# A change to a kernel

A Trainium2 kernel in Tile for eight cores. Each change is traced through the code before it is run; then its result is given, and at the end why.

## The inputs

From the reference program:

~~~python
D_MODEL = 2048
BATCH = 1
SEQ = 512
DEPTH = 1
CONV_WIDTH = D_MODEL // 2
CONV_KERNEL = 31
ATTN_WIDTH = D_MODEL - CONV_WIDTH
N_HEADS = 16
HEAD_DIM = ATTN_WIDTH // N_HEADS
MIX_WIDTH = CONV_WIDTH + ATTN_WIDTH
DILATED_PATTERNS = ((128, 1), (512, 4), (2048, 16))
SPLITS = (CONV_WIDTH, CONV_WIDTH, CONV_WIDTH, ATTN_WIDTH, ATTN_WIDTH, ATTN_WIDTH, ATTN_WIDTH)
IN_WIDTH = sum(SPLITS)
SPLIT_POINTS = tuple(int(i) for i in np.cumsum(SPLITS)[:-1])
RMS_EPS = 1e-6
LN_EPS = 1e-5
MASK_VALUE = -1e30
kernel_name = "hybrid_conformer_conv_dilated_attn"
_drawn_inputs = setup_float32
def setup_float32(seed: int = 0) -> dict:
    key = jax.random.key(0)
    ks = jax.random.split(key, 13)
    f32 = jnp.float32
    nrm = lambda k, shape, scale: jax.random.normal(k, shape, f32) * scale
    return {
        "x": nrm(ks[0], (BATCH, SEQ, D_MODEL), 1.0),
        "norm_g": 1.0 + nrm(ks[1], (DEPTH, D_MODEL), 0.02),
        "w_in": nrm(ks[2], (DEPTH, D_MODEL, IN_WIDTH), D_MODEL ** -0.5),
        "conv_w": nrm(ks[3], (DEPTH, CONV_KERNEL, CONV_WIDTH), CONV_KERNEL ** -0.5),
        "conv_b": nrm(ks[4], (DEPTH, CONV_WIDTH), 0.01),
        "conv_norm_g": 1.0 + nrm(ks[5], (DEPTH, CONV_WIDTH), 0.02),
        "conv_norm_b": nrm(ks[6], (DEPTH, CONV_WIDTH), 0.01),
        "conv_pw_w": nrm(ks[7], (DEPTH, CONV_WIDTH, CONV_WIDTH), CONV_WIDTH ** -0.5),
        "conv_pw_b": nrm(ks[8], (DEPTH, CONV_WIDTH), 0.01),
        "q_norm_g": 1.0 + nrm(ks[9], (DEPTH, HEAD_DIM), 0.02),
        "k_norm_g": 1.0 + nrm(ks[10], (DEPTH, HEAD_DIM), 0.02),
        "w_out": nrm(ks[11], (DEPTH, MIX_WIDTH, D_MODEL), MIX_WIDTH ** -0.5),
    }
def setup_float32(seed=0):
    import zlib
    import numpy as np
    out = dict(_drawn_inputs(seed))
    spreads = {}
    factors = {'norm_g': 6.809,
     'conv_b': 36.335,
     'conv_norm_g': 33.959,
     'conv_norm_b': 64.0,
     'conv_pw_b': 52.396,
     'q_norm_g': 8.0,
     'k_norm_g': 8.0}
    for name, (base, spread) in spreads.items():
        noise = np.random.default_rng([zlib.crc32(name.encode()), seed]).standard_normal(out[name].shape)
        drawn = base * np.exp(spread * noise) if base else spread * noise
        out[name] = jnp.asarray(drawn.astype(out[name].dtype))
    for name, factor in factors.items():
        out[name] = (out[name] * factor).astype(out[name].dtype)
    return out
def setup_inputs():
    return {k: jnp.asarray(v).astype(jnp.bfloat16) for k, v in setup_float32(0).items()}
~~~

## The kernel

This version passes the check below. Lines that stand in the diff are not repeated here, as marked.

~~~python
import ml_dtypes
import numpy as np
from concourse import mybir
import concourse.bass as bass
from concourse.kernels.custom_comms.operand import get_peer_info
from concourse.libnrt import PhysicalAddress, logical_to_physical_core_id
BF = mybir.dt.bfloat16
F32 = mybir.dt.float32
# ... lines 9 to 14 stand in the diff
        "x": (None, None, all8),
        "norm_g": (None, all8),
        "conv_w": (None, None, all8),
        "conv_b": (None, all8),
        "w_out": (None, None, all8),
    }
def _mask_table():
    i = np.arange(128)[:, None]
    xx = np.arange(512)[None, :]
    d = i + 384 - xx
    c = ((d >= 0) & (d <= 128)).astype(np.float64)
    c += (d >= 0) & (d % 4 == 0)
    c += (d >= 0) & (d % 16 == 0)
    return np.where(c > 0, -np.log(np.maximum(c, 1.0)), 1e30).astype(np.float32)
def _const_table():
    p = np.arange(128)
    ident = (p[:, None] == p[None, :]).astype(np.float32)
    rep32 = (p[:, None] % 32 == np.arange(32)[None, :]).astype(np.float32)
    return np.concatenate([ident, rep32], axis=1)
def kernel(tc, ins, outs):
    nc = tc.nc
    x = ins["x"][0]
    w_in = ins["w_in"][0].rearrange("(r k p) (s c) -> p k r s c", k=2, p=128, s=7)
    out = outs[0][0]
# ... lines 39 to 51 stand in the diff
            return inst
        h_all = [[T([128, 8, 256], BF, f"h_all{kt}{th}") for th in range(2)] for kt in range(2)]
        ss_all = T([128, 8, 4], F32, "ss_all")
        c_all = T([128, 8, 64], BF, "c_all")
        sga_all = T([128, 8, 64], BF, "sga_all")
        yb_all = [T([128, 8, 128], BF, f"yb_all{b}") for b in range(4)]
        ya_all = [T([128, 4, 8, 64], BF, f"ya_all{i}") for i in range(2)]
        o_all = [h_all[0][0], h_all[0][1], h_all[1][0], h_all[1][1]]
        shared = [t[:] for t in (*h_all[0], *h_all[1], ss_all, c_all, sga_all, *yb_all, *ya_all)]
        x_t = T([128, 4, 256], BF, "x_t")
        ident = T([128, 128], BF, "ident")
        identf_t = T([128, 160], F32, "identf_t")
        stage_g = T([2, 128], BF, "stage_g")
        stage_c = T([32, 128], BF, "stage_c")
        stage = T([32, 128], BF, "stage")
        g2 = T([128, 2, 64], BF, "g2")
        w_val, w_glu, w_bg, w_ag = (T([128, 2, 8, 128], BF, f"w_{n}") for n in ("val", "glu", "bg", "ag"))
        w_qkv = T([128, 2, 8, 384], BF, "w_qkv")
        w_pw = T([128, 8, 1024], BF, "w_pw")
        w_o = T([128, 16, 256], BF, "w_o")
        mask = T([128, 512], F32, "mask")
        warm = T([128, 512], BF, "warm")
        nc.vector.memset(warm[:], 0.0)
        neghalf = T([128, 8], F32, "neghalf")
        nc.vector.memset(neghalf[:], -0.5)
        with tc.collective(replica_groups=GROUPS, shared_outs=shared, sems=18) as cc, tc.manual_schedule():
            sem_i = [0]
            def bcast(dst, src, **kw):
                s = cc.sems[sem_i[0]]
                sem_i[0] += 1
                inc = cc.remote_dma_broadcast_einops(dst, src, remote_sem=s, **kw)
                cc.wait_inc(s, inc, acquire=[dst])
            nc.sync.dma_start(out=ident[:], in_=ident_d[:, :])
            pid = nc.sync.partition_id()
            for hf in range(2):
                nc.scalar.dma_start(out=x_t[:, 2 * hf:2 * hf + 2, :],
                                    in_=x[hf * 256:(hf + 1) * 256, :].rearrange("(t p) c -> p t c", p=128))
            nc.scalar.dma_start(out=stage_g[:], in_=ins["norm_g"][0].rearrange("(r c) -> r c", c=128))
            act_first = T([128, 8], F32, "act_first")
            nc.scalar.activation(act_first[:], neghalf[:], ACT.Tanh)
            nc.vector.memset(stage_c[:], 0.0)
            onesk = T([128, 128], BF, "onesk")
            nc.vector.memset(onesk[:], 1.0 / 1024.0)
            up = T([128, 546], BF, "up")
            nc.vector.memset(up[:, 0:32], 0.0)
            nc.vector.memset(up[:, 544:546], 0.0)
            def load_w(dst, s, kt, dep=None):
                i = nc.sync.dma_start(out=dst, in_=w_in[:, kt, :, s, bass.ds(pid * 128, 128)])
                if dep is not None:
                    after(i, dep)
                return i
            load_w(w_val[:, 0], 0, 0)
            load_w(w_glu[:, 0], 1, 0)
            nc.sync.dma_start(out=identf_t[:], in_=consts_d[:, :])
            identf = identf_t[:, 0:128]
            rep32 = identf_t[:, 128:160]
            nc.sync.dma_start(out=stage_c[0:31, :], in_=ins["conv_w"][0])
            row = 0
            rows = {}
            for nm, n in (("conv_norm_g", 8), ("conv_norm_b", 8), ("conv_pw_b", 8), ("conv_b", 1)):
                nc.sync.dma_start(out=stage[row:row + n, :], in_=ins[nm][0].rearrange("(r c) -> r c", c=128))
                rows[nm] = (row, row + n)
                row += n
            nrow = row
# ... lines 116 to 131 stand in the diff
            def h_evict(kt, th, eng):
                h_ = hs[kt, th] = T([128, 256], BF, f"hs{kt}{th}")
                if eng == "v":
                    i = nc.vector.tensor_scalar(h_[:], hps[kt, th][:], gv[:, kt:kt + 1], None, ALU.mult)
                else:
                    i = nc.scalar.activation(h_[:], hps[kt, th][:], ACT.Identity, scale=gv[:, kt:kt + 1])
                return i
            def h_send(kt, th):
                bcast(h_all[kt][th][:], hs[kt, th][:], repeat="R p t -> S p R t")
                return cc.last_trigger
            transp(0, 0)
            nc.tensor.matmul(gps[:], stage_g[:], ident[0:2, 0:2], start=True, stop=True)
            nc.vector.tensor_copy(gv[:], gps[:])
            transp(0, 1)
            h_evict(0, 0, "v")
            h_send(0, 0)
            e01 = h_evict(0, 1, "s")
            h_send(0, 1)
            load_w(w_bg[:, 0], 6, 0, e01)
            load_w(w_ag[:, 0], 2, 0)
            transp(1, 0)
            transp(1, 1)
            ssp = T([128, 4], F32, "ssp")
            junk = T([128, 256], F32, "junk")
            for t in range(4):
                nc.scalar.activation(junk[:], x_t[:, t, :], ACT.Square, accum_out=ssp[:, t:t + 1])
            bcast(ss_all[:], ssp[:], repeat="R p t -> S p R t")
            warmup(7)
            def proj(z, w, kt, ths=(0, 1), rs=range(8)):
                i = None
                for th in ths:
                    for r in rs:
                        i = nc.tensor.matmul(z[:, th * 256:(th + 1) * 256], w[:, kt, r, :], h_all[kt][th][:, r, :],
# ... lines 165 to 174 stand in the diff
                                 skip_group_check=True)
            after(h_evict(1, 0, "v"), m0)
            h_send(1, 0)
            e11 = h_evict(1, 1, "v")
# ... lines 179 to 189 stand in the diff
            proj(z_glu, w_glu, 0, (1,))
            msx = T([128, 4], F32, "msx")
            nc.vector.tensor_reduce(msx[:], ss_all[:].rearrange("p r t -> p t r"), mybir.AxisListType.X, ALU.add)
            nc.vector.tensor_scalar(msx[:], msx[:], 1.0 / 2048.0, 1e-6, ALU.mult, ALU.add)
            rstd = T([128, 4], F32, "rstd")
# ... lines 195 to 208 stand in the diff
                                     start=True, stop=True)
            cw = T([128, 32], F32, "cw")
            nc.vector.tensor_copy(cw[:], cwp[:].rearrange("p g j -> p (g j)"))
            proj(z_bg, w_bg, 0)
# ... lines 213 to 219 stand in the diff
            nc.scalar.activation(rbc[:], rps[:], ACT.Copy)
            dw = T([128, 32, 32], BF, "dw")
            nc.vector.tensor_tensor(dw[:], cw[:].unsqueeze(2).broadcast_to([128, 32, 32]),
# ... lines 223 to 467 stand in the diff
                pa_of = lambda r: PhysicalAddress.from_phys(
                    logical_to_physical_core_id(arm.logical - rank + r, arm.node_id_4), node_id=arm.node_id_4)
# ... lines 470 to 479 stand in the diff
~~~

## The check

Each version is built for the chip and then run in the instruction-level simulator with its race detector on. The run must end, and the outputs must be finite and agree with the reference within bounds. A version can fail by a data race, a semaphore race, a deadlock, NaN or inf, wrong values, a read of memory that it has not written, or a refusal by the build. The simulator fills memory that was never written with NaN and refuses most reads of bytes that still belong to an earlier tile. Tile gives a tile its slot at its first write; tiles of one tag take their slots in the order in which the code first writes them, while other ready work may be reordered; a deadlock over slots is found when the kernel is built. The race detector takes semaphore waits and drains, with what follows from them, as order. Queue order serves between TensorE's matmuls and transposes, except in the row-tile case below; on another engine it does not order a compute instruction's write after an earlier compute instruction's read, whatever the distance. It also counts as data races, when nothing orders them, two engines on one PSUM bank and 32-partition quadrant, reads included; two matmuls from different row tiles of one tiling mode into one bank and quadrant; and two Pool instructions in which different Q7 cores both read or both write the same 16 partitions, the cores being counted from each operand's start partition. A wait on an engine's compute instruction covers its earlier compute instructions. Most reads of SBUF or PSUM bytes last written under another tensor's name are refused, padding included.

## Change 1, to the kernel above

~~~diff
--- before.py
+++ after.py
@@ -9,6 +9,23 @@
 ACT = mybir.ActivationFunctionType
 ALU = mybir.AluOpType
 GROUPS = [list(range(8))]
+FINAL = [2, 3, 0, 1]
+ORDER = (
+    "glu1:P: val1:P: zg:D: tg:A: zv:D: up:D: us12:D: us11:A: us10:D: us23:D: us31:D: us21:D: us01:A: us22:D: us33:A: "
+    "us20:D: us13:A: us03:D: us02:D: us30:D: q10:P:4 us00:A: q00:P:5 us32:D: conv:P:6 cv:D: q20:P:7 bc_c:P: q30:P:1 "
+    "mu:P:0 q31:P: dd:D: dsq:A: q01:P: q32:P: q02:P: var:P:6 ve:D: lr:P: sq3:A: q21:P: sq0:A: red3:D: m23:D: rp3:P: "
+    "red0:D: q22:P: lrb:D: lrp:P:0 sq2:A: m20:D: l1:D: q11:P: q12:P: rp0:P: red2:D: zn3:D: m22:D: rp2:P: ag10:P: "
+    "l2:D: l3:P: ag11:P: zk3:A: zk0:A: sq1:A: red1:D: m21:D: zk2:A: zn0:D: T0:P:6 tl:A: zn2:D: T3:P:0 rp1:P: qkT3:A: "
+    "bg10:P: zk1:A: zsa:D: zn1:D: T2:P:3 qkT0:A: qkT2:A: un:D: bg11:P: zsb:D: tta:A: T1:P:0 qkT1:A: S2:P:63 pw0:P:0 "
+    "sga:D: mx20:D: mx21:D: S3:P:26 mx30:D: vt2:A: mx31:D: pw1:P: ex20:A: ex21:A: ex30:A: S1:P:73 mx10:D: mx11:D: "
+    "bc_sga:P: S0:P:26 ex10:A: mx00:D: ex11:A: rl21:D: rl30:D: mx01:D: ex01:A: pw2:P: pw3:P: rl20:D: dl21:D: rl10:D: "
+    "ex00:A: dl30:D: P30:P:7 y10:D: dl20:D: dl10:D: pt30:A: P21:P:3 y11:D: ya1:D: pt21:D: ex31:A: P20:P:2 pt20:A: "
+    "rl31:D: rl11:D: dl11:D: P10:P:6 pt10:A: P11:P:0 vt3:A: dl31:D: P31:P:7 bc_ya1:P: vt0:A: vt1:A: O2:P:3 ya0:D: "
+    "pt11:A: rl00:D: dl00:D: P00:P:2 pt31:A: bc_ya0:P: pt00:A: O1:P:6 rl01:D: dl01:D: P01:P:1 pt01:D: ttb:A: "
+    "poa21:P:5 sgb:D: yb2:D: yb1:D: bc_yb2:P: O3:P:4 yb3:D: bc_yb1:P: O0:P:0 yb0:D: poa01:P:7 poa11:P:2 bc_yb3:P: "
+    "poa20:P:5 bc_yb0:P: poa30:P:1 poa31:P:1 poa00:P:7 pob2:P:5 pob3:P:1 pob0:P:7 pob1:P:2 fin2:D: fin3:D: fin0:D: "
+    "poa10:P:2 fin1:D:"
+).split()
 def input_shard_spec():
     all8 = ("core_a", "core_b", "hbm")
     return {
@@ -39,13 +56,11 @@
     consts_d = nc.inline_tensor(_const_table(), name="consts_tab")
     ident_d = nc.inline_tensor(np.eye(128, dtype=ml_dtypes.bfloat16), name="ident_tab")
     mask_d = nc.inline_tensor(_mask_table(), name="mask_tab")
-    with tc.sbuf_pool(name="sb", bufs=1) as sb, tc.psum_pool(name="ps", bufs=4) as ps:
+    with tc.sbuf_pool(name="sb", bufs=1) as sb, tc.psum_pool(name="ps", bufs=1) as ps:
         def T(shape, dt, name):
             return sb.tile(shape, dt, name=name)
-        def PZ(shape, name):
-            return ps.tile(shape, F32, name=name, tag="z")
-        def PS(shape, name):
-            return ps.tile(shape, F32, name=name, tag="s")
+        def PK(shape, name, bank):
+            return ps.tile(shape, F32, name=name, tag=f"k{bank}")
         def after(inst, dep):
             tc.add_manual_dep(inst.ins, dep.ins.name,
                               mybir.DependencyInfo(mybir.DependencyClass.Sync, mybir.DependencyReason.DATA))
@@ -116,16 +131,16 @@
             for j, nm in enumerate(("q_norm_g", "k_norm_g")):
                 nc.sync.dma_start(out=g2[:, j, :], in_=ins[nm][0:1, :].broadcast_to([128, 64]))
             def warmup(n):
-                wp = PZ([128, 512], "wp")
+                wp = PK([128, 512], "wp", 0)
                 for i in range(n):
                     nc.tensor.matmul(wp[:], warm[:, 0:128], warm[:], start=True, stop=True)
             warmup(5)
-            gps = PS([128, 2], "gps")
+            gps = PK([128, 2], "gps", 3)
             gv = T([128, 2], F32, "gv")
             hps = {}
             hs = {}
             def transp(kt, th):
-                hp = hps[kt, th] = PS([128, 256], f"hp{kt}{th}")
+                hp = hps[kt, th] = PK([128, 256], f"hp{kt}{th}", (4, 5, 6, 7)[2 * kt + th])
                 for j in range(2):
                     nc.tensor.matmul(hp[:, j * 128:(j + 1) * 128], x_t[:, 2 * th + j, kt * 128:(kt + 1) * 128], ident[:],
                                      start=True, stop=True)
@@ -165,10 +180,10 @@
                                              start=(kt == 0 and th == 0 and r == 0), stop=(kt == 1 and r == 7),
                                              skip_group_check=True)
                 return i
-            z_val = PZ([128, 512], "z_val")
-            z_glu = PZ([128, 512], "z_glu")
-            z_bg = PZ([128, 512], "z_bg")
-            z_ag = PZ([128, 512], "z_ag")
+            z_val = PK([128, 512], "z_val", 0)
+            z_glu = PK([128, 512], "z_glu", 1)
+            z_bg = PK([128, 512], "z_bg", 2)
+            z_ag = PK([128, 512], "z_ag", 3)
             m0 = proj(z_val, w_val, 0, (0,), range(1))
             for r in range(1, 8):
                 nc.tensor.matmul(z_val[:, 0:256], w_val[:, 0, r, :], h_all[0][0][:, r, :], start=False, stop=False,
@@ -179,11 +194,11 @@
             h_send(1, 1)
             load_w(w_val[:, 1], 0, 1, e11)
             load_w(w_glu[:, 1], 1, 1)
+            for kt in range(2):
+                for sec in range(3):
+                    load_w(w_qkv[:, kt, :, sec * 128:(sec + 1) * 128], 3 + sec, kt)
             load_w(w_bg[:, 1], 6, 1)
             load_w(w_ag[:, 1], 2, 1)
-            for kt in range(2):
-                for s in range(3):
-                    load_w(w_qkv[:, kt, :, s * 128:(s + 1) * 128], 3 + s, kt)
             nc.sync.dma_start(out=mask[:], in_=mask_d[:, :])
             proj(z_glu, w_glu, 0, (0,))
             proj(z_val, w_val, 0, (1,))
@@ -195,14 +210,14 @@
             nc.gpsimd.tensor_tensor(rstd[:], msx[:], neghalf[:, 0:4], ALU.pow)
             epsx = T([128, 4], F32, "epsx")
             nc.vector.tensor_scalar(epsx[:], msx[:], 1e-6, None, ALU.mult)
-            vecs_ps = PS([128, 32], "vecs_ps")
+            vecs_ps = PK([128, 32], "vecs_ps", 6)
             nc.tensor.matmul(vecs_ps[:, 0:nrow], stage[0:nrow, :], ident[0:nrow, 0:nrow], start=True, stop=True)
             vecs = T([128, 32], F32, "vecs")
             nc.vector.tensor_copy(vecs[:, 0:nrow], vecs_ps[:, 0:nrow])
             def V(nm):
                 a, b = rows[nm]
                 return vecs[:, a:b]
-            cwp = PS([128, 4, 8], "cwp")
+            cwp = PK([128, 4, 8], "cwp", 7)
             for s in range(4):
                 for g in range(4):
                     nc.tensor.matmul(cwp[32 * s:32 * s + 32, g, :], stage_c[:, 32 * g:32 * g + 32], ident[0:32, 8 * s:8 * s + 8],
@@ -213,7 +228,7 @@
             proj(z_ag, w_ag, 0)
             rb4 = T([128, 4, 128], F32, "rb4")
             nc.vector.tensor_copy(rb4[:], rstd[:].unsqueeze(2).broadcast_to([128, 4, 128]))
-            rps = PS([128, 512], "rps")
+            rps = PK([128, 512], "rps", 5)
             for b in range(4):
                 nc.tensor.matmul(rps[:, b * 128:(b + 1) * 128], rb4[:, b, :], identf, start=True, stop=True)
             rbc = T([128, 512], F32, "rbc")
@@ -223,245 +238,253 @@
                                     rep32.unsqueeze(1).broadcast_to([128, 32, 32]), ALU.mult)
             gqk = T([128, 64], F32, "gqk")
             nc.vector.scalar_tensor_tensor(gqk[:], g2[:, 0, :], -0.125, g2[:, 1, :], ALU.mult, ALU.mult)
-            proj(z_val, w_val, 1)
-            zv = T([128, 512], F32, "zv")
-            nc.vector.tensor_tensor(zv[:], z_val[:], rbc[:], ALU.mult)
-            proj(z_glu, w_glu, 1)
-            zg = T([128, 512], F32, "zg")
-            nc.vector.tensor_tensor(zg[:], z_glu[:], rbc[:], ALU.mult)
-            tg = T([128, 512], F32, "tg")
-            nc.scalar.activation(tg[:], zg[:], ACT.Tanh, scale=0.5)
-            nc.vector.scalar_tensor_tensor(up[:, 32:544], tg[:], 1.0, zv[:], ALU.add, ALU.mult)
+            fl = lambda t: t[:].rearrange("p s t -> p (s t)")
+            bc = lambda nm: V(nm).unsqueeze(2).broadcast_to([128, 8, 64])
+            t_ = {}
+            act = nc.scalar.activation
+            dve = nc.vector
+            def copy(eng, dst, src):
+                if eng == "A":
+                    return act(dst, src, ACT.Copy)
+                return dve.tensor_copy(dst, src)
+            def SB(name, shape, dt=F32):
+                t_[name] = T(shape, dt, name)
+                return t_[name][:]
+            def PT(name, shape, bank):
+                t_[name] = PK(shape, name, bank)
+                return t_[name][:]
+            up_ = up
             us = T([128, 4, 520], BF, "us")
-            for s in range(4):
-                for g in range(4):
-                    dst, src = us[32 * s:32 * s + 32, g, :], up[32 * g:32 * g + 32, 2 + 8 * s:522 + 8 * s]
-                    if g == 3:
-                        nc.scalar.activation(dst, src, ACT.Copy)
-                    else:
-                        nc.vector.tensor_copy(dst, src)
-            def gate(z, nm):
-                zs = T([128, 512], F32, f"zs_{nm}")
-                nc.vector.tensor_tensor(zs[:], z[:], rbc[:], ALU.mult)
-                tt = T([128, 512], F32, f"tt_{nm}")
-                nc.scalar.activation(tt[:], zs[:], ACT.Tanh, scale=0.5)
-                return zs, tt
-            proj(z_bg, w_bg, 1)
-            proj(z_ag, w_ag, 1)
-            zsb, ttb = gate(z_bg, "bg")
-            zsa, tta = gate(z_ag, "ag")
-            sgb = T([128, 512], F32, "sgb")
+            vt = T([128, 4, 128], BF, "vt")
+            qkT = T([128, 2, 512], BF, "qkT")
+            yb = T([128, 512], BF, "yb")
+            ya = T([128, 8, 64], BF, "ya")
+            y1 = T([128, 8, 64], F32, "y1")
             sga = T([128, 8, 64], BF, "sga")
-            zq = [PZ([128, 384], f"zq{b}") for b in range(4)]
-            def qkv(b, kt, rs=range(8)):
-                for r in rs:
-                    nc.tensor.matmul(zq[b][:], h_all[kt][b // 2][:, r, (b % 2) * 128:(b % 2) * 128 + 128], w_qkv[:, kt, r, :],
-                                     start=(kt == 0 and r == 0), stop=(kt == 1 and r == 7))
-            qkT = T([128, 2, 512], BF, "qkT")
-            vt = T([128, 4, 128], BF, "vt")
-            zn, rps_, sps, pe, lss, dl, pps = {}, {}, {}, {}, {}, {}, {}
-            yb = T([128, 512], BF, "yb")
-            def N1(b):
-                z = zq[b]
-                sqb = T([128, 256], F32, f"sqb{b}")
-                nc.scalar.activation(sqb[:], z[:, 0:256], ACT.Square)
-                nc.scalar.activation(vt[:, b, :], z[:, 256:384], ACT.Identity, scale=rstd[:, b:b + 1])
-                msb = T([128, 4], F32, f"msb{b}")
-                nc.vector.tensor_reduce(msb[:], sqb[:].rearrange("p (h d) -> p h d", h=4), mybir.AxisListType.X, ALU.add)
-                nc.vector.tensor_scalar(msb[:], msb[:], 1.0 / 64.0, epsx[:, b:b + 1], ALU.mult, ALU.add)
-                rps_[b] = T([128, 4], F32, f"rp{b}")
-                nc.gpsimd.tensor_tensor(rps_[b][:], msb[:], neghalf[:, 0:4], ALU.pow)
-            def N2(b):
-                z, rp = zq[b], rps_[b]
-                n_ = zn[b] = T([128, 256], BF, f"zn{b}")
+            oss = [T([128, 256], BF, f"os{t}") for t in range(4)]
+            wpv = ins["conv_pw_w"][0].rearrange("(t p) c -> p t c", p=128)
+            wov = ins["w_out"][0].rearrange("(t p) c -> p t c", p=128)
+            def gate_zs(z, nm):
+                dve.tensor_tensor(SB(f"zs{nm}", [128, 512]), z[:], rbc[:], ALU.mult)
+            def gate_tt(nm):
+                act(SB(f"tt{nm}", [128, 512]), t_[f"zs{nm}"][:], ACT.Tanh, scale=0.5)
+            def st_qkv(b, part, banks):
+                if part == 0:
+                    PT(f"zq{b}", [128, 384], banks[0])
+                kt = min(part, 1)
+                for r in (range(8), range(4), range(4, 8))[part]:
+                    nc.tensor.matmul(t_[f"zq{b}"][:], h_all[kt][b // 2][:, r, (b % 2) * 128:(b % 2) * 128 + 128],
+                                     w_qkv[:, kt, r, :], start=(kt == 0 and r == 0), stop=(kt == 1 and r == 7))
+            def st_us(s_, g, eng):
+                copy(eng, us[32 * s_:32 * s_ + 32, g, :], up[32 * g:32 * g + 32, 2 + 8 * s_:522 + 8 * s_])
+            def st_conv(bank):
+                cps = PT("cps", [128, 512], bank)
+                for j in range(8):
+                    for g in range(4):
+                        nc.tensor.matmul(cps[32 * g:32 * g + 32, :], dw[:, g * 8 + j, :], us[:, g, j:j + 512],
+                                         start=(j == 0), stop=(j == 7))
+            def st_cv():
+                cv = SB("cv", [128, 8, 64], BF)
+                i = dve.tensor_scalar(cv.rearrange("p s t -> p (s t)"), t_["cps"][:], 0.5, V("conv_b"), ALU.mult, ALU.add)
+                for q in range(4):
+                    d = nc.sync.dma_start(out=w_pw[:, 2 * q:2 * q + 2, :], in_=wpv[:, 2 * q:2 * q + 2, :])
+                    if q == 0:
+                        after(d, i)
+                nc.sync.dma_start(out=w_o[:, 8:16, :], in_=wov[:, 8:16, :])
+                nc.sync.dma_start(out=w_o[:, 0:8, :], in_=wov[:, 0:8, :])
+            def st_mu(bank):
+                mu = PT("mu", [128, 64], bank)
+                for r in range(8):
+                    nc.tensor.matmul(mu, onesk[:], c_all[:, r, :], start=(r == 0), stop=(r == 7))
+            def st_var(bank):
+                var = PT("var", [64, 1], bank)
+                for r in range(8):
+                    nc.tensor.matmul(var, t_["dsq"][:, r, :], onesk[:, 0:1], start=(r == 0), stop=(r == 7))
+            def st_pw(i, banks):
+                if i == 0:
+                    PT("pwp", [128, 8, 64], banks[0])
+                for m in (2 * i, 2 * i + 1):
+                    for k in range(8):
+                        nc.tensor.matmul(t_["pwp"][:, m, :], w_pw[:, k, m * 128:(m + 1) * 128], t_["un"][:, k, :],
+                                         start=(k == 0), stop=(k == 7))
+            hslice = lambda t, h: t[:, 4 * h:4 * h + 4, :].rearrange("p s t -> p (s t)")
+            def st_y1(h):
+                dve.scalar_tensor_tensor(y1[:, 4 * h:4 * h + 4, :], t_["pwp"][:, 4 * h:4 * h + 4, :], 0.5,
+                                         V("conv_pw_b")[:, 4 * h:4 * h + 4].unsqueeze(2).broadcast_to([128, 4, 64]),
+                                         ALU.mult, ALU.add)
+            def st_zn(b):
+                z, rp = t_[f"zq{b}"], t_[f"rp{b}"]
+                if f"n{b}" not in t_:
+                    SB(f"n{b}", [128, 256], BF)
                 for hd in range(2):
-                    nc.vector.scalar_tensor_tensor(n_[:, hd * 64:(hd + 1) * 64], z[:, hd * 64:(hd + 1) * 64], rp[:, hd:hd + 1],
-                                                   gqk[:], ALU.mult, ALU.mult)
-                nc.vector.tensor_tensor(n_[:, 128:256].rearrange("p (h d) -> p h d", h=2),
-                                        z[:, 128:256].rearrange("p (h d) -> p h d", h=2),
-                                        rp[:, 2:4].unsqueeze(2).broadcast_to([128, 2, 64]), ALU.mult)
-            def TT(b):
-                tp = PS([128, 2, 128], f"tp{b}")
+                    sl = slice(hd * 64, (hd + 1) * 64)
+                    dve.scalar_tensor_tensor(t_[f"n{b}"][:, sl], z[:, sl], rp[:, hd:hd + 1], gqk[:], ALU.mult, ALU.mult)
+            def st_zk(b, eng):
+                z, rp = t_[f"zq{b}"], t_[f"rp{b}"]
+                if f"n{b}" not in t_:
+                    SB(f"n{b}", [128, 256], BF)
+                n_ = t_[f"n{b}"]
+                if eng == "A":
+                    for hd in range(2):
+                        sl = slice(128 + hd * 64, 128 + (hd + 1) * 64)
+                        act(n_[:, sl], z[:, sl], ACT.Identity, scale=rp[:, 2 + hd:3 + hd])
+                else:
+                    dve.tensor_tensor(n_[:, 128:256].rearrange("p (h d) -> p h d", h=2),
+                                      z[:, 128:256].rearrange("p (h d) -> p h d", h=2),
+                                      rp[:, 2:4].unsqueeze(2).broadcast_to([128, 2, 64]), ALU.mult)
+            def st_T(b, bank):
+                tp = PT(f"tp{b}", [128, 2, 128], bank)
                 for j in range(2):
-                    nc.tensor.matmul(tp[:, j, :], zn[b][:, j * 128:(j + 1) * 128], ident[:], start=True, stop=True)
-                nc.scalar.activation(qkT[:, :, b * 128:(b + 1) * 128], tp[:], ACT.Copy)
-            def S(b):
-                n = (b + 1) * 128
-                sp = {}
+                    nc.tensor.matmul(tp[:, j, :], t_[f"n{b}"][:, j * 128:(j + 1) * 128], ident[:], start=True, stop=True)
+            def st_S(b, banks):
                 for hd in range(2):
                     hs_ = slice(hd * 64, hd * 64 + 64)
-                    sp[hd] = PS([128, n], f"sp{b}{hd}")
-                    nc.tensor.matmul(sp[hd][:], qkT[hs_, 0, b * 128:(b + 1) * 128], qkT[hs_, 1, 0:n], start=True, stop=True)
-                for hd in range(2):
-                    sm = T([128, n], F32, f"sm{b}{hd}")
-                    mx = T([128, 1], F32, f"mx{b}{hd}")
-                    nc.vector.tensor_tensor_reduce(sm[:], sp[hd][:], mask[:, (3 - b) * 128:512], 1.0, 3e38,
-                                                   ALU.add, ALU.min, mx[:])
-                    sps[b, hd] = (sm, mx)
-            def E(b):
-                n = (b + 1) * 128
-                for hd in range(2):
-                    sm, nmx = sps[b, hd]
-                    pe[b, hd] = T([128, n], BF, f"pe{b}{hd}")
-                    ls = T([128, 1], F32, f"ls{b}{hd}")
-                    nc.scalar.activation(pe[b, hd][:], sm[:], ACT.Exp, scale=-1.0, bias=nmx[:], accum_out=ls[:])
-                    rl = T([128, 1], F32, f"rl{b}{hd}")
-                    nc.vector.reciprocal(rl[:], ls[:])
-                    dl[b, hd] = T([128, 128], BF, f"dl{b}{hd}")
-                    nc.vector.tensor_scalar(dl[b, hd][:], ident[:], rl[:], None, ALU.mult)
-            def P(b):
-                n = (b + 1) * 128
-                for hd in range(2):
-                    pp = PS([128, n], f"pp{b}{hd}")
-                    for j in range(b + 1):
-                        nc.tensor.matmul(pp[:, j * 128:(j + 1) * 128], pe[b, hd][:, j * 128:(j + 1) * 128], dl[b, hd][:],
-                                         start=True, stop=True)
-                    pps[b, hd] = T([128, n], BF, f"pt{b}{hd}")
-                    if hd == 0:
-                        nc.scalar.activation(pps[b, hd][:], pp[:], ACT.Copy)
-                    else:
-                        nc.vector.tensor_copy(pps[b, hd][:], pp[:])
-            def O(b):
-                op = PS([128, 128], f"op{b}")
+                    sp = PT(f"sp{b}{hd}", [128, (b + 1) * 128], banks[hd])
+                    nc.tensor.matmul(sp, qkT[hs_, 0, b * 128:(b + 1) * 128], qkT[hs_, 1, 0:(b + 1) * 128], start=True, stop=True)
+            def st_mx(b, hd):
+                sm = SB(f"sm{b}{hd}", [128, (b + 1) * 128])
+                dve.tensor_tensor_reduce(sm, t_[f"sp{b}{hd}"][:], mask[:, (3 - b) * 128:512], 1.0, 3e38, ALU.add, ALU.min,
+                                         SB(f"mx{b}{hd}", [128, 1]))
+            def st_ex(b, hd):
+                act(SB(f"pe{b}{hd}", [128, (b + 1) * 128], BF), t_[f"sm{b}{hd}"][:], ACT.Exp, scale=-1.0,
+                    bias=t_[f"mx{b}{hd}"][:], accum_out=SB(f"ls{b}{hd}", [128, 1]))
+            def st_P(b, hd, bank):
+                pp = PT(f"pp{b}{hd}", [128, (b + 1) * 128], bank)
+                for j in range(b + 1):
+                    sl = slice(j * 128, (j + 1) * 128)
+                    nc.tensor.matmul(pp[:, sl], t_[f"pe{b}{hd}"][:, sl], t_[f"dl{b}{hd}"][:], start=True, stop=True)
+            def st_O(b, bank):
+                op = PT(f"op{b}", [128, 128], bank)
                 for hd in range(2):
                     hs_ = slice(hd * 64, hd * 64 + 64)
                     for j in range(b + 1):
-                        nc.tensor.matmul(op[hs_, :], vt[:, j, hs_], pps[b, hd][:, j * 128:(j + 1) * 128],
+                        nc.tensor.matmul(op[hs_, :], vt[:, j, hs_], t_[f"pt{b}{hd}"][:, j * 128:(j + 1) * 128],
                                          start=(j == 0), stop=(j == b))
-                nc.vector.scalar_tensor_tensor(yb[:, b * 128:(b + 1) * 128], op[:], 0.5, sgb[:, b * 128:(b + 1) * 128],
-                                               ALU.mult, ALU.mult)
-                bcast(yb_all[b][:], yb[:, b * 128:(b + 1) * 128], repeat="R p t -> S p R t")
-            qkv(0, 0)
-            cps = PS([128, 512], "cps")
-            for j in range(8):
-                for g in range(4):
-                    nc.tensor.matmul(cps[32 * g:32 * g + 32, :], dw[:, g * 8 + j, :], us[:, g, j:j + 512],
-                                     start=(j == 0), stop=(j == 7))
-            cv = T([128, 8, 64], BF, "cv")
-            nc.vector.tensor_scalar(cv[:].rearrange("p s t -> p (s t)"), cps[:], 0.5, V("conv_b"), ALU.mult, ALU.add)
-            bcast(c_all[:], cv[:], rearrange="R p S t -> S p R t")
-            wpv = ins["conv_pw_w"][0].rearrange("(t p) c -> p t c", p=128)
-            wov = ins["w_out"][0].rearrange("(t p) c -> p t c", p=128)
-            for q in range(2):
-                i = nc.sync.dma_start(out=w_pw[:, 4 * q:4 * q + 4, :], in_=wpv[:, 4 * q:4 * q + 4, :])
-                if q == 0:
-                    after(i, cc.last_trigger)
-            nc.sync.dma_start(out=w_o[:, 8:16, :], in_=wov[:, 8:16, :])
-            nc.sync.dma_start(out=w_o[:, 0:8, :], in_=wov[:, 0:8, :])
-            nc.vector.scalar_tensor_tensor(sgb[:], ttb[:], 1.0, zsb[:], ALU.add, ALU.mult)
-            nc.vector.scalar_tensor_tensor(sga[:].rearrange("p s t -> p (s t)"), tta[:], 1.0, zsa[:], ALU.add, ALU.mult)
-            bcast(sga_all[:], sga[:], rearrange="R p S t -> S p R t")
-            qkv(1, 0)
-            qkv(2, 0)
-            mu = PS([128, 64], "mu")
-            for r in range(8):
-                nc.tensor.matmul(mu[:], onesk[:], c_all[:, r, :], start=(r == 0), stop=(r == 7))
-            dd = T([128, 8, 64], F32, "dd")
-            nc.vector.tensor_tensor(dd[:], c_all[:], mu[:].unsqueeze(1).broadcast_to([128, 8, 64]), ALU.subtract)
-            dsq = T([128, 8, 64], BF, "dsq")
-            nc.scalar.activation(dsq[:], dd[:], ACT.Square)
-            qkv(3, 0)
-            var = PS([64, 1], "var")
-            for r in range(8):
-                nc.tensor.matmul(var[:], dsq[:, r, :], onesk[:, 0:1], start=(r == 0), stop=(r == 7))
-            ve = T([64, 1], F32, "ve")
-            nc.vector.tensor_scalar(ve[:], var[:], 1e-5, None, ALU.add)
-            lr = T([64, 1], F32, "lr")
-            nc.gpsimd.tensor_tensor(lr[:], ve[:], neghalf[0:64, 0:1], ALU.pow)
-            lrb = T([64, 128], F32, "lrb")
-            nc.vector.tensor_copy(lrb[:], lr[:].broadcast_to([64, 128]))
-            qkv(0, 1)
-            lrp = PS([128, 64], "lrp")
-            nc.tensor.matmul(lrp[:], lrb[:], identf[0:64, 0:64], start=True, stop=True)
-            bc = lambda nm: V(nm).unsqueeze(2).broadcast_to([128, 8, 64])
-            fl = lambda t: t[:].rearrange("p s t -> p (s t)")
-            l1 = T([128, 8, 64], F32, "l1")
-            nc.vector.tensor_tensor(l1[:], dd[:], lrp[:].unsqueeze(1).broadcast_to([128, 8, 64]), ALU.mult)
-            N1(0)
-            l2 = T([128, 8, 64], F32, "l2")
-            nc.vector.tensor_tensor(l2[:], l1[:], bc("conv_norm_g"), ALU.mult)
-            qkv(1, 1)
-            l3 = T([128, 8, 64], F32, "l3")
-            nc.vector.tensor_tensor(l3[:], l2[:], bc("conv_norm_b"), ALU.add)
-            N1(1)
-            N2(0)
-            tl = T([128, 8, 64], F32, "tl")
-            nc.scalar.activation(tl[:], l3[:], ACT.Tanh, scale=0.5)
-            un = T([128, 8, 64], BF, "un")
-            nc.vector.scalar_tensor_tensor(fl(un), fl(tl), 1.0, fl(l3), ALU.add, ALU.mult)
-            qkv(2, 1)
-            TT(0)
-            N1(2)
-            N2(1)
-            pwp = PS([128, 8, 64], "pwp")
-            def pw(ms):
-                for m in ms:
-                    for k in range(8):
-                        nc.tensor.matmul(pwp[:, m, :], w_pw[:, k, m * 128:(m + 1) * 128], un[:, k, :],
-                                         start=(k == 0), stop=(k == 7))
-            qkv(3, 1, range(4))
-            S(0)
-            TT(1)
-            qkv(3, 1, range(4, 8))
-            N1(3)
-            E(0)
-            N2(2)
-            S(1)
-            TT(2)
-            pw(range(2))
-            P(0)
-            E(1)
-            N2(3)
-            S(2)
-            pw(range(2, 4))
-            O(0)
-            TT(3)
-            P(1)
-            E(2)
-            pw(range(4, 6))
-            S(3)
-            O(1)
-            pw(range(6, 8))
-            E(3)
-            P(2)
-            y1 = T([128, 8, 64], F32, "y1")
-            nc.vector.scalar_tensor_tensor(y1[:], pwp[:], 0.5, bc("conv_pw_b"), ALU.mult, ALU.add)
-            ya = T([128, 8, 64], BF, "ya")
-            for hf in range(2):
-                f = lambda t: t[:, 4 * hf:4 * hf + 4, :].rearrange("p s t -> p (s t)")
-                nc.vector.scalar_tensor_tensor(f(ya), f(y1), 0.5, f(sga_all), ALU.mult, ALU.mult)
-                bcast(ya_all[hf][:], ya[:, 4 * hf:4 * hf + 4, :], repeat="R p m t -> S p m R t")
-            po = [None] * 4
-            def po_b(t, start):
-                for r in range(8):
-                    nc.tensor.matmul(po[t][:], yb_all[t][:, r, :], w_o[:, 8 + r, :], start=(start and r == 0),
-                                     stop=(not start and r == 7))
-            def po_a(t, start):
-                for m in range(8):
-                    nc.tensor.matmul(po[t][:], ya_all[m // 4][:, m % 4, 2 * t:2 * t + 2, :], w_o[:, m, :],
-                                     start=(start and m == 0), stop=(not start and m == 7))
-            oss = []
-            def fin(t):
-                os_ = T([128, 256], BF, f"os{t}")
-                nc.vector.tensor_tensor(os_[:], po[t][:], x_t[:, t, :], ALU.add)
-                oss.append(os_)
-            for t in range(4):
-                po[t] = PZ([128, 256], f"po{t}")
-            po_b(0, True)
-            O(2)
-            P(3)
-            po_b(1, True)
-            O(3)
-            po_a(0, False)
-            fin(0)
-            po_b(2, True)
-            po_a(1, False)
-            fin(1)
-            po_a(2, False)
-            fin(2)
-            po_a(3, True)
-            po_b(3, False)
-            fin(3)
+            po_n = [0] * 4
+            def po_mm(t, lw, banks):
+                if po_n[t] == 0:
+                    PT(f"po{t}", [128, 256], banks[0])
+                for l, w in lw:
+                    po_n[t] += 1
+                    nc.tensor.matmul(t_[f"po{t}"][:], l, w, start=(po_n[t] == 1), stop=(po_n[t] == 16))
+            def bcq(nm):
+                if nm == "c":
+                    bcast(c_all[:], t_["cv"][:], rearrange="R p S t -> S p R t")
+                elif nm == "sga":
+                    bcast(sga_all[:], sga[:], rearrange="R p S t -> S p R t")
+                elif nm[:2] == "ya":
+                    h = int(nm[2])
+                    bcast(ya_all[h][:], ya[:, 4 * h:4 * h + 4, :], repeat="R p m t -> S p m R t")
+                else:
+                    b = int(nm[2])
+                    bcast(yb_all[b][:], yb[:, b * 128:(b + 1) * 128], repeat="R p t -> S p R t")
+            n_of = lambda b: (b + 1) * 128
+            SINGLE = dict(
+                val1=lambda: proj(z_val, w_val, 1),
+                glu1=lambda: proj(z_glu, w_glu, 1),
+                zv=lambda: dve.tensor_tensor(SB("zv", [128, 512]), z_val[:], rbc[:], ALU.mult),
+                zg=lambda: dve.tensor_tensor(SB("zg", [128, 512]), z_glu[:], rbc[:], ALU.mult),
+                tg=lambda: act(SB("tg", [128, 512]), t_["zg"][:], ACT.Tanh, scale=0.5),
+                up=lambda: dve.scalar_tensor_tensor(up[:, 32:544], t_["tg"][:], 1.0, t_["zv"][:], ALU.add, ALU.mult),
+                cv=st_cv,
+                zsb=lambda: gate_zs(z_bg, "b"),
+                zsa=lambda: gate_zs(z_ag, "a"),
+                ttb=lambda: gate_tt("b"),
+                tta=lambda: gate_tt("a"),
+                sgb=lambda: dve.scalar_tensor_tensor(SB("sgb", [128, 512]), t_["ttb"][:], 1.0, t_["zsb"][:], ALU.add, ALU.mult),
+                sga=lambda: dve.scalar_tensor_tensor(fl(sga), t_["tta"][:], 1.0, t_["zsa"][:], ALU.add, ALU.mult),
+                dd=lambda: dve.tensor_tensor(SB("dd", [128, 8, 64]), c_all[:],
+                                             t_["mu"][:].unsqueeze(1).broadcast_to([128, 8, 64]), ALU.subtract),
+                dsq=lambda: act(SB("dsq", [128, 8, 64], BF), t_["dd"][:], ACT.Square),
+                ve=lambda: dve.tensor_scalar(SB("ve", [64, 1]), t_["var"][:], 1e-5, None, ALU.add),
+                lr=lambda: nc.gpsimd.tensor_tensor(SB("lr", [64, 1]), t_["ve"][:], neghalf[0:64, 0:1], ALU.pow),
+                lrb=lambda: dve.tensor_copy(SB("lrb", [64, 128]), t_["lr"][:].broadcast_to([64, 128])),
+                l1=lambda: dve.tensor_tensor(SB("l1", [128, 8, 64]), t_["dd"][:],
+                                             t_["lrp"][:].unsqueeze(1).broadcast_to([128, 8, 64]), ALU.mult),
+                tl=lambda: act(SB("tl", [128, 8, 64]), t_["l3"][:], ACT.Tanh, scale=0.5),
+                un=lambda: dve.scalar_tensor_tensor(SB("un", [128, 8, 64], BF).rearrange("p s t -> p (s t)"), fl(t_["tl"]), 1.0,
+                                                    fl(t_["l3"]), ALU.add, ALU.mult),
+            )
+            def issue(nm, eng, banks):
+                f, d = nm.rstrip("0123456789"), [int(c) for c in nm[len(nm.rstrip("0123456789")):]]
+                ve = dve if eng == "D" else nc.gpsimd
+                if nm.startswith("bc_"):
+                    bcq(nm[3:])
+                elif nm in SINGLE:
+                    SINGLE[nm]()
+                elif nm[:3] in ("bg1", "ag1"):
+                    proj(*((z_bg, w_bg) if f == "bg" else (z_ag, w_ag)), 1, (d[1],))
+                elif nm in ("l2", "l3"):
+                    src, g = (t_["l1"], "conv_norm_g") if nm == "l2" else (t_["l2"], "conv_norm_b")
+                    ve.tensor_tensor(SB(nm, [128, 8, 64]), src[:], bc(g), ALU.mult if nm == "l2" else ALU.add)
+                elif nm[:2] == "y1":
+                    st_y1(int(nm[2]))
+                elif f == "ya":
+                    dve.scalar_tensor_tensor(hslice(ya, d[0]), hslice(y1, d[0]), 0.5, hslice(sga_all, d[0]), ALU.mult, ALU.mult)
+                elif f == "q":
+                    st_qkv(d[0], d[1], banks)
+                elif f == "us":
+                    st_us(d[0], d[1], eng)
+                elif f == "conv":
+                    st_conv(banks[0])
+                elif f == "mu":
+                    st_mu(banks[0])
+                elif f == "var":
+                    st_var(banks[0])
+                elif f == "lrp":
+                    nc.tensor.matmul(PT("lrp", [128, 64], banks[0]), t_["lrb"][:], identf[0:64, 0:64], start=True, stop=True)
+                elif f == "pw":
+                    st_pw(d[0], banks)
+                elif f == "sq":
+                    act(SB(f"sqb{d[0]}", [128, 256]), t_[f"zq{d[0]}"][:, 0:256], ACT.Square)
+                elif f == "vt":
+                    act(vt[:, d[0], :], t_[f"zq{d[0]}"][:, 256:384], ACT.Identity, scale=rstd[:, d[0]:d[0] + 1])
+                elif f == "red":
+                    dve.tensor_reduce(SB(f"msr{d[0]}", [128, 4]), t_[f"sqb{d[0]}"][:].rearrange("p (h d) -> p h d", h=4),
+                                      mybir.AxisListType.X, ALU.add)
+                elif nm[:2] == "m2":
+                    b = int(nm[2])
+                    dve.tensor_scalar(SB(f"msb{b}", [128, 4]), t_[f"msr{b}"][:], 1.0 / 64.0, epsx[:, b:b + 1], ALU.mult, ALU.add)
+                elif f == "rp":
+                    nc.gpsimd.tensor_tensor(SB(nm, [128, 4]), t_[f"msb{d[0]}"][:], neghalf[:, 0:4], ALU.pow)
+                elif f == "zn":
+                    st_zn(d[0])
+                elif f == "zk":
+                    st_zk(d[0], eng)
+                elif f == "T":
+                    st_T(d[0], banks[0])
+                elif f == "qkT":
+                    copy(eng, qkT[:, :, d[0] * 128:(d[0] + 1) * 128], t_[f"tp{d[0]}"][:])
+                elif f == "S":
+                    st_S(d[0], banks)
+                elif f == "mx":
+                    st_mx(*d)
+                elif f == "ex":
+                    st_ex(*d)
+                elif f == "rl":
+                    dve.reciprocal(SB(nm, [128, 1]), t_[f"ls{d[0]}{d[1]}"][:])
+                elif f == "dl":
+                    dve.tensor_scalar(SB(nm, [128, 128], BF), ident[:], t_[f"rl{d[0]}{d[1]}"][:], None, ALU.mult)
+                elif f == "P":
+                    st_P(*d, banks[0])
+                elif f == "pt":
+                    copy(eng, SB(nm, [128, n_of(d[0])], BF), t_[f"pp{d[0]}{d[1]}"][:])
+                elif f == "O":
+                    st_O(d[0], banks[0])
+                elif f == "yb":
+                    sl = slice(d[0] * 128, (d[0] + 1) * 128)
+                    dve.scalar_tensor_tensor(yb[:, sl], t_[f"op{d[0]}"][:], 0.5, t_["sgb"][:, sl], ALU.mult, ALU.mult)
+                elif f == "pob":
+                    po_mm(d[0], [(yb_all[d[0]][:, r, :], w_o[:, 8 + r, :]) for r in range(8)], banks)
+                elif f == "poa":
+                    po_mm(d[0], [(ya_all[d[1]][:, m, 2 * d[0]:2 * d[0] + 2, :], w_o[:, 4 * d[1] + m, :]) for m in range(4)], banks)
+                elif f == "fin":
+                    dve.tensor_tensor(oss[d[0]][:], t_[f"po{d[0]}"][:], x_t[:, d[0], :], ALU.add)
+                else:
+                    raise ValueError(nm)
+            for item in ORDER:
+                nm, eng, bk = item.split(":")
+                issue(nm, eng, [int(c) for c in bk])
             root_sems = [cc.sems[sem_i[0] + t] for t in range(4)]
             for arm in tc.SwitchCoreId([mybir.EngineType.Pool]):
                 rank = arm.logical % 8
@@ -470,10 +493,10 @@
                 root = pa_of(0)
                 mask_of = lambda pa: get_peer_info(pa, root).peer_dma_mask
                 total = sum(bin(mask_of(pa_of(r))).count("1") for r in range(8)) if rank == 0 else 0
-                for t in range(4):
+                for t in FINAL:
                     cc.remote_dma(o_all[t][:, rank, :], oss[t][:], remote_sem=root_sems[t], pid=root.pnc,
                                   routing_id=root.rid, dma_engine_mask=mask_of(arm.pa))
                     if rank == 0:
                         cc.wait_inc(root_sems[t], total, acquire=[o_all[t][:]])
-            for t in range(4):
+            for t in FINAL:
                 nc.sync.dma_start(out=out[t * 128:(t + 1) * 128, :], in_=o_all[t][:].rearrange("p r c -> p (r c)"))
~~~

### Trace

1. The hunks, in order.
   - Hunk 1 adds `FINAL` and the schedule string `ORDER`.
   - Hunk 2 changes PSUM from tags `z` and `s` (4 slots each) to `k0`..`k7` with `bufs=1`.
   - Hunk 3 puts `wp` on bank 0, `gps` on 3 and `hp` on 4 to 7.
   - Hunk 4 puts `z_val`, `z_glu`, `z_bg`, `z_ag` on 0 to 3.
   - Hunk 5 moves the `w_qkv` loads ahead of the second `w_bg`/`w_ag` loads.
   - Hunk 6 puts `vecs_ps` on 6 and `cwp` on 7. Hunk 7 puts `rps` on 5.
   - Hunk 8 replaces straight-line code by `issue` over `ORDER`; `l3` and some copies change engine, `w_pw` loads in four pieces after `cv`, and the output sums are split.
   - Hunk 9 sends and stores in `FINAL` order.

2. PSUM space: eight tags, one slot each, padded to a bank. That is 8 × 2 KiB = 16 KiB, exactly PSUM. The largest tile is [128, 512] F32, 2048 bytes, and `zq` is 1536. It fits.

3. Is a bank's next tile ever written before its old tile's last reader in program order? That could be a slot cycle. Early part: `wp` has only PE accessors, so `z_val` follows on bank 0. `gps` is read by the `gv` copy before `z_ag`. `hp01`, `hp10`, `hp11` are evicted before `rps`, `vecs_ps`, `cwp`.

4. The same question over `ORDER`, bank by bank.
   - Bank 0: z_val (zv), mu (dd), lrp (l1), tp3 (qkT3), tp1 (qkT1), pwp (y10, y11), pp11 (pt11), op0. `lrp:P:0` comes after `dd`, `T3:P:0` after `l1`, `T1:P:0` after `qkT3`, `pw0` after `qkT1`, `P11` after `y11`, `O0` after `pt11`.
   - Bank 1: z_glu (zg), zq3 (sq3, zn3, zk3, vt3), pp01 (pt01), po3. `vt3` stands before `P01:P:1`, and `pt01` before `poa30`.
   - Bank 2: z_bg (zsb), sp30 (mx30), sp00 (mx00), pp20 (pt20), pp00 (pt00), po1. `zsb` precedes `S3:P:26`, and `pt00` precedes `poa11:P:2`.
   - Bank 3: z_ag (zsa), tp2 (qkT2), sp21 (mx21), sp11 (mx11), pp21 (pt21), op2. `zsa` precedes `T2:P:3`; `pt21` precedes `O2`.
   - Bank 4: hp00, zq1 (sq1, zk1, zn1, vt1), op3. `vt1` precedes `O3:P:4`.
   - Bank 5: rps (rbc), zq0 (sq0, zk0, zn0, vt0), po2. `vt0` precedes `poa21:P:5`.
   - Bank 6: vecs_ps, cps (cv), var (ve), tp0 (qkT0), sp20 (mx20), sp31 (mx31), sp01 (mx01), pp10 (pt10), op1. Each reader stands first.
   - Bank 7: cwp (cw), zq2 (sq2, zk2, zn2, vt2), sp10 (mx10), pp30 (pt30), pp31 (pt31), po0. `vt2` precedes `S1:P:73`; `pt31` precedes `poa01`.
   No cycle is found.

5. Does each item find its operands written?
   - `us`: four entries for each of s = 0, 1, 2, 3, sixteen in all, before `conv`.
   - `zq`: for b = 3 the order is q30, q31, q32, then sq3; b = 0, 2, 1 likewise. Parts are `range(8)` at kt 0, then r 0..3 and 4..7 at kt 1, so start and stop fall once.
   - `red`, `m2`, `rp`, `zn`/`zk`, `T`, `qkT` follow one another per block. `rp1` precedes `zk1` and `zn1`; `qkT1` precedes `S2`, which reads columns of blocks 0 to 2. `qkT3` precedes `S3`.
   - `mx`, `ex`, `rl`, `dl`, `P`, `pt` occur for all eight (b, hd). `O2` comes after vt0, vt1, vt2, pt20, pt21; `O3` after vt3, pt31; `O0` after pt00, pt01.
   - `ttb` precedes `sgb`, which precedes `yb2`. `y1` halves and `bc_sga` precede `ya1` and `ya0`.

6. Does the parser misroute a name? `"zg:D:"` splits into three parts. `ag10` gives `f` = `ag`, d = [1, 0], so th = 0. `m20` and `mx20` differ in their second letter. `ya1` is not caught by `nm[:2] == "y1"`. `ve`, `cv`, `lr` are in `SINGLE`. No name reaches `raise ValueError`.

7. Output sums. po2: poa21 (4), poa20 (4), pob2 (8) = 16, then fin2. po1: poa11, pob1, poa10 = 16, then fin1. `start=(po_n[t] == 1)` and `stop=(po_n[t] == 16)` match, and the `w_o` indices `4 * d[1] + m` and `8 + r` cover 16 rows once.

8. Operand legality. `l3` on Pool reads `l2` and `vecs`, both SBUF; Pool never receives a PSUM operand. DVE instructions take at most one PSUM tensor (`dd`: c_all and mu; `st_zn`: z and gqk). ACT `zk` uses `Identity` with a [128, 1] SBUF scale. `msr` is F32, so no low-precision reduction arises. `us` copies have one input each, so no quadrant pair arises.

9. Could ACT and DVE meet on one bank, as `zn3:D` and `zk3:A` on bank 1? The Trainium skill's PSUM page makes even two reads a collision, but both use the same tile, and Tile orders same-bank pairs of two engines within a tensor. Closed.

10. Row tiles: `st_S` uses K = 64 at partitions 0 and 64. The two heads go to different banks (6 and 3, 2 and 6, 7 and 3, 2 and 6). Bank 6 carries sp20 (row 0) and then sp31 (row 64); `mx20` reads between, so the second waits on DVE. `st_O` and `st_conv` vary only the column tile. Closed.

11. Removed order: `after(i, cc.last_trigger)` becomes `after(d, i)` on the `cv` instruction. `w_pw` and `w_o` are fresh tiles and `pw` and `po` depend on the DMAs through the tiles, so only timing moves. The four pieces cover k = 0..7.

12. Semaphores: 4 h, 1 ss, 1 c, 1 sga, 2 ya, 4 yb = 13, plus 4 roots = 17, against `sems=18`. The index is fixed at trace time alike on all cores. Every broadcast's source stands earlier in the code, so no cross-core circular wait forms. `root_sems[t]` stays keyed by t under `FINAL`.

13. Does a peer overwrite the root's `h_all`, reused as `o_all`, too early? The first send is t = 2, into `h_all[1][0]`. It needs fin2, hence `yb_all[2]` from the root, hence the root's `O2` on PE. All q, val, glu, ag and bg matmuls precede `O2` in the PE queue, and matmuls complete in order as the Trainium skill's TensorE page states. The later sends come after O3, O0 and O1 on the same queue. Closed for all four.

14. SBUF: growth is only four small `msr` tiles, and the rest are renamed or moved; a rough sum is near 180 KiB against 208. `SB` names are distinct, and `n{b}` is guarded against a second allocation.

15. The numbers: the 0.5 factors, `epsx`, masks and `gqk` are unchanged, and only summation order in `po` moves. Lines left out do not touch the new items. Nothing stands as a fault. The riskiest new access is the one-slot bank reuse, such as `S1:P:73` over `zq2`, closed by `vt2:A:` standing before it. Forecast: the version should pass.

Verdict before the run: it passes the check (chance of passing: 90 in 100).

### Result

The version passed the check.

## Why change 1 passed

A near version deadlocked:

~~~text
concourse.bass_interp.DeadlockException: Deadlock detected!
Tile z_val_209 (needed by I-213, InstMatmult from kernel.py::179) is waiting for a slot of tag 'k0' of pool 'ps' (bufs=1); all of that tag's slots are held by hp10_187.
If the tiles on a line above must be live at the same time, raise bufs= for their tag or give some of them another tag.
Core 0, ins I-214, InstMatmult from kernel.py::189 deadlocked waiting for instruction I-213, InstMatmult from kernel.py::179 to start in instruction I-214
Core 0, ins I-215, InstMatmult from kernel.py::189 deadlocked waiting for instruction I-214, InstMatmult from kernel.py::189 to start in instruction I-215
[cut]
~~~

From that version to this one:

~~~diff
--- before.py
+++ after.py
@@ -132,14 +132,14 @@
                 nc.sync.dma_start(out=g2[:, j, :], in_=ins[nm][0:1, :].broadcast_to([128, 64]))
             def warmup(n):
-                wp = PK([128, 512], "wp", 7)
+                wp = PK([128, 512], "wp", 0)
                 for i in range(n):
                     nc.tensor.matmul(wp[:], warm[:, 0:128], warm[:], start=True, stop=True)
             warmup(5)
-            gps = PK([128, 2], "gps", 6)
+            gps = PK([128, 2], "gps", 3)
             gv = T([128, 2], F32, "gv")
             hps = {}
             hs = {}
             def transp(kt, th):
-                hp = hps[kt, th] = PK([128, 256], f"hp{kt}{th}", (4, 5, 0, 1)[2 * kt + th])
+                hp = hps[kt, th] = PK([128, 256], f"hp{kt}{th}", (4, 5, 6, 7)[2 * kt + th])
                 for j in range(2):
                     nc.tensor.matmul(hp[:, j * 128:(j + 1) * 128], x_t[:, 2 * th + j, kt * 128:(kt + 1) * 128], ident[:],
~~~

The place that could most easily break is the early use of bank 0. The code holds `after(h_evict(1, 0, "v"), m0)`, and `m0` is the first write of `z_val`: the eviction of `hp10` waits for a `z_val` matmul. So `hp10`, read only by that eviction, must not hold `z_val`'s bank.

The near version's `(4, 5, 0, 1)[2 * kt + th]` gave `hp10` bank 0, where `PK([128, 512], "z_val", 0)` also stands. Its message says `z_val_209`, needed by I-213, waits for `k0`, held by `hp10_187`. The slot needs the eviction, and the eviction needs `m0`. The printed part of the message does not show that second edge; it follows from the `after` line. I-214 is likely the following `z_val` loop, queued behind.

`(4, 5, 6, 7)` moves `hp10` to bank 6, whose next tile, `vecs_ps`, comes after the eviction. Bank 0 now goes to `wp`, which only PE writes and nothing reads. `wp` also left bank 7, now `hp11`'s: `warmup(7)` runs before `hp11` is evicted, so keeping it there would likely have closed another cycle (not run). The rule, one slot per tag released after its tile's last access, comes from the code's `bufs=1` and the message. The kernel before the change was protected by separate `z` and `s` tags.

On a chip. No chip run of this version is shown, and a pass in the simulator leaves that open.

The trace in hindsight. The forecast was right. Steps 3 and 4, the walk over banks, decided it, and their bank lists recount correctly. Step 3 compared program order only: it placed the `hp` evictions before `rps`, `vecs_ps` and `cwp`, but never followed `after(h_evict(1, 0, "v"), m0)`, nor counted the second `wp` of `warmup(7)`.

Step 15 named the right kind of risk, one-slot bank reuse, but its example, `S1:P:73` over `zq2`, is not the pair that broke: the near version broke at `hp10` and `z_val` on `k0`. Its "Lines left out do not touch the new items" could have been checked, since every range that the listing marks as left out stands in the diff. The pass settles slots, space and values in the simulator.

To carry over. When PSUM tiles are pinned to one-slot banks, check each reuse against manual dependencies as well as program order: an old tile's last reader must not wait for an instruction that needs the new tile's first write.
